# A change to a kernel

A Trainium2 kernel in raw Bass. Each change is traced through the code before it is run; then its result is given, and at the end why.

## The inputs

From the reference program:

~~~python
D_MODEL = 1024
BATCH = 1
SEQ = 256
DEPTH = 1
CHUNK = 64
HEAD_DIM = 64
N_HEADS_SB = 4
N_HEADS_CH = 8
CONV_CH = 256
CONV_WIDTH = 3
N_PREV_CHUNKS = 8
BAND = (N_PREV_CHUNKS + 1) * CHUNK
REL_CLIP = 128
Q_BLOCK = 128
D_SB = N_HEADS_SB * HEAD_DIM
D_CH = N_HEADS_CH * HEAD_DIM
D_MIX = D_SB + D_CH + CONV_CH
D_IN = 3 * D_SB + 3 * D_CH + 3 * CONV_CH
N_OUT_GROUPS = D_MIX // HEAD_DIM
D_FF = ((8 * D_MODEL // 3 + 255) // 256) * 256
EPS = 1e-6
GMLP_WIDTH = 768
GMLP_GROUPS = 4
GMLP_GROUP_DIM = GMLP_WIDTH // GMLP_GROUPS
GMLP_CHUNK = 128
HEADS_PER_GROUP = 4
DILATED_GROUPS = ((128, 1), (512, 4), (2048, 16))
N_ATTN_GROUPS = 3
N_ATTN_HEADS = N_ATTN_GROUPS * HEADS_PER_GROUP
ATTN_WIDTH = N_ATTN_HEADS * HEAD_DIM
ATTN_OUT_WIDTH = HEADS_PER_GROUP * HEAD_DIM
ATTN_BLOCK = 128
ROPE_THETA = 500000.0
ROT_DIM = HEAD_DIM // 4
N_BRANCHES = 2
IN_WIDTH = 2 * GMLP_WIDTH + 3 * ATTN_WIDTH + N_BRANCHES * D_MODEL
D_FF_2 = 2816
_drawn_inputs = setup_inputs
def setup_inputs(seed=0):
    out = dict(first_inputs(seed))
    for name, value in second_inputs(seed + 1).items():
        if name != "x":
            out[name + "_2"] = value
    return out
def setup_inputs(seed=0):
    import zlib
    import numpy as np
    out = dict(_drawn_inputs(seed))
    spreads = {}
    factors = {'q_norm_w': 4.219,
     'k_norm_w': 5.337,
     'out_norm_w': 3.388,
     'ffn_norm_w': 4.665,
     'mix_norm_g_2': 7.198,
     'gmlp_norm_g_2': 27.676,
     'ffn_norm_g_2': 16.537,
     'conv_b_2': 47.222,
     'final_norm_g_2': 8.111,
     'b_spatial_2': 3.419}
    for name, (base, spread) in spreads.items():
        noise = np.random.default_rng([zlib.crc32(name.encode()), seed]).standard_normal(out[name].shape)
        drawn = base * np.exp(spread * noise) if base else spread * noise
        out[name] = __import__('jax').numpy.asarray(drawn.astype(out[name].dtype))
    for name, factor in factors.items():
        out[name] = (out[name] * factor).astype(out[name].dtype)
    return out
~~~

## The kernel

This version passes the check below. Parts that the changes do not touch are left out, as marked.

~~~python
import concourse.bass as bass
from concourse import mybir
import numpy as np
F32 = mybir.dt.float32
F32R = mybir.dt.float32r
I32 = mybir.dt.int32
ALU = mybir.AluOpType
ACT = mybir.ActivationFunctionType
AX = mybir.AxisListType
D = 1024
FF = 2816
NF = FF // 128
KT = D // 128
EPS = 1e-6
# ... lines 15 to 18 left out
UNIT = 1024
XT = 264
# ... lines 21 to 26 left out
V_ON, V_QK, V_CW, V_GG, V_C2, V_CB, V_N = 0, 8, 10, 16, 22, 88, 110
# ... lines 28 to 57 left out
        units.append([(name, k, c0, 128) for k in range(KT)])
    def groups(name, cols):
        for c0, w in cols:
# ... lines 61 to 74 left out
    for c0 in CONV_COLS:
# ... lines 76 to 93 left out
class Queue:
    def __init__(self, sem):
        self.sem, self.count, self.ops, self.seen = sem, 0, [], {}
    def wait(self, *tokens):
        for sem, value in tokens:
            if self.seen.get(sem.name, 0) < value:
                self.seen[sem.name] = value
                self.ops.append((None, sem, value))
    def __call__(self, fn, *tokens, inc=True):
        self.wait(*tokens)
        self.ops.append([fn, inc])
        if inc:
            self.count += 1
            return (self.sem, self.count)
    def mark(self):
        if not self.ops[-1][1]:
            self.ops[-1][1] = True
            self.count += 1
        return (self.sem, self.count)
    def dma(self, sem, value, fn, *tokens):
        self.wait(*tokens)
        self.ops.append((fn, sem))
        return (sem, value)
    def play(self, eng):
        for op in self.ops:
            if op[0] is None:
                eng.wait_ge(op[1], op[2])
            elif op[1] is True:
                op[0](eng).then_inc(self.sem, 1)
# ... lines 123 to 126 left out
def two_block_program(nc, T, out):
    units = weight_units()
    NU = len(units)
    NR, NH, LA = 4, 7, 5
    def at(off, name, shape, dt=F32):
        return nc.alloc_sbuf_tensor_at(name, shape, dt, offset=off)
    class Arena:
        def __init__(self, lo, hi=229360):
# ... lines 135 to 144 left out
    M = Arena(16512)
    vec = M("vec", [128, V_N])
# ... lines 147 to 162 left out
    xb_h, xb_l = xb[:, :, 0, :], xb[:, :, 1, :]
# ... lines 164 to 172 left out
    pb = [nc.alloc_psum_tensor(f"bank{i}", [128, 512], F32) for i in range(8)]
    def semaphore(name):
        return nc.alloc_semaphore(f"s_{name}")
    sraw = [semaphore(f"raw{i}") for i in range(NR)]
    P, A, V, G = [Queue(semaphore(n)) for n in ("pe", "act", "dve", "pool")]
    S = Queue(None)
    def mm(o, l, r, start, stop, *w, inc=False):
        return P(lambda e: e.matmul(o, l, r, start=start, stop=stop), *w, inc=inc)
# ... lines 181 to 184 left out
    def tr(o, i):
        P(lambda e: e.transpose(o, i, ident[:, :]), id_tok, inc=False)
    def act(o, i, f, *w, **kw):
        return A(lambda e: e.activation(o, i, f, **kw), *w)
    def copy(o, i, *w, **kw):
        return act(o, i, ACT.Copy, *w, **kw)
    def vcopy(o, i, *w):
        return V(lambda e: e.tensor_copy(o, i), *w)
    def tt(q, o, a, b, op, *w):
        return q(lambda e: e.tensor_tensor(out=o, in0=a, in1=b, op=op), *w)
    def ts(q, o, a, s1, s2, op0, op1, *w):
        if op1 is None:
            return q(lambda e: e.tensor_scalar(o, a, s1, None, op0=op0), *w)
        return q(lambda e: e.tensor_scalar(o, a, s1, s2, op0=op0, op1=op1), *w)
    def stt(o, a, s, b, op0, op1, *w):
        return V(lambda e: e.scalar_tensor_tensor(out=o, in0=a, scalar=s, in1=b, op0=op0, op1=op1), *w)
    def rsum(o, i, *w):
        return V(lambda e: e.tensor_reduce(o, i, AX.X, ALU.add), *w)
    def reciprocal(o, i, *w):
        return V(lambda e: e.reciprocal(o, i), *w)
    def low(o, src, hi, *w):
        return tt(V, o, src, hi.bitcast(F32), ALU.subtract, *w)
    def low_gain(o, src, gain, hi, *w):
        return stt(o, src, gain, hi.bitcast(F32), ALU.mult, ALU.subtract, *w)
    def memset(o, v, *w):
        return G(lambda e: e.memset(o, v), *w)
    def select(o, pattern, op, fill, base, cm, *w):
        return G(lambda e: e.affine_select(out=o, in_=o, compare_op=op, fill=fill, base=base,
                                           pattern=pattern, channel_multiplier=cm), *w)
    def inv_sqrt(o, i, n, *w):
        return tt(G, o, i, half[:, 0:n], ALU.pow, half_tok, *w)
    def flat(ap):
        return ap.rearrange("p a b -> p (a b)")
    def by64(ap):
        return ap.rearrange("p (g d) -> p g d", d=64)
    def over64(ap):
        return ap.unsqueeze(2).broadcast_to([128, ap.shape[1], 64])
    weights = {"split": 0, "load": 0, "unit": 0, "hold": False}
# ... lines 223 to 234 left out
    def load_unit(u):
        c, o = u // 2, slice(u % 2 * UNIT, u % 2 * UNIT + UNIT)
        raw_tok[u] = S.dma(semaphore(f"unit{u}"), 16, lambda e: e.dma_start(raw[c][:, o], T["w"][c - 2][:, o]))
        weights["load"] = c + 1
    def split_half(u, i):
        o = slice(i * 512, i * 512 + 512)
        src = first[:, 2 * u + i, XT:XT + 512]
        h, l = whi[u][:, o], wlo[u][:, o]
        whi_tok[u, i] = copy(h, src, first_tok[2 * u + i])
        wlo_tok[u, i] = wlo_tok[u] = low(l, src, h, whi_tok[u, i])
        weights["split"] = u + 1
    def split_to(u):
        while weights["split"] <= min(u, NU - 1) and not weights["hold"]:
            n = weights["split"]
# ... lines 249 to 251 left out
            src = raw[c % NR][:, (n % 2) * UNIT:(n % 2 + 1) * UNIT]
            h, l = whi[n % NH][:, :], wlo[n % NH][:, :]
            used_before = [wfree[n - NH]] if n >= NH else []
            whi_tok[n] = copy(h, src, raw_tok[n], *used_before)
            wlo_tok[n] = low(l, src, h, whi_tok[n])
            weights["split"] += 1
# ... lines 258 to 263 left out
    def later(fn):
        pending.append(fn)
# ... lines 266 to 270 left out
    def unit(u):
        split_to(u + LA)
        run_pending()
        P.wait(wlo_tok[u])
        return whi[u % NH], wlo[u % NH]
    def release(u):
        wfree[u] = P.mark()
        return wfree[u]
    bank_free = {i: [] for i in range(8)}
    def token_unit(u, ts_, xh, xl, banks, ready):
        h, l = unit(u)
        w = units[u][0][3]
        for t in ts_:
            for i, (_, k, _, _) in enumerate(units[u]):
# ... lines 285 to 287 left out
    def feature_unit(u, bank, x, ready):
        h, l = unit(u)
        for k in range(KT):
            mm(pb[bank][:, :], h[:, k * 128:k * 128 + 128], flat(x[:, k, :, :]), k == 0, False,
               *(bank_free[bank] if k == 0 else []), *ready(k))
        for k in range(KT):
            mm(pb[bank][:, 0:256], l[:, k * 128:k * 128 + 128], x[:, k, 0, :], False, k == KT - 1)
        return release(u)
    def join(o, bank, p, *w):
        a = copy(o, pb[bank][:, 256:512], p, *w)
        v = tt(V, o, pb[bank][:, 0:256], o, ALU.add, a)
        bank_free[bank] = [v]
        return v
    acc_tok = {}
    def out_unit(u, ts_, lh, ll, first, last, *w, halves=(0, 1)):
        h, l = unit(u)
        for t in ts_:
            for hf in halves:
# ... lines 306 to 309 left out
                if last:
                    acc_tok[t, hf] = P.mark()
# ... lines 312 to 318 left out
    def add_norm(t, slot, name, to):
        sqs = []
        for hf in range(2):
            bank = 4 + 2 * t + hf
            c = slice(hf * 512, hf * 512 + 512)
            v = tt(V, xres[:, t, c], pb[bank][:, :], xres[:, t, c], ALU.add, acc_tok[t, hf], *norm_tok["x"])
            bank_free[bank] = [v]
            sqs.append(act(to[:, c], xres[:, t, c], ACT.Square, v, *norm_tok[f"xn{hf}"], scale=1.0 / 32,
                           accum_out=ss[:, 2 * t + hf:2 * t + hf + 1]))
        norm_tok["x"] = [sqs[1]]
        g = ts(G, mean[:, t:t + 1], ss[:, 2 * t:2 * t + 1], ss[:, 2 * t + 1:2 * t + 2], EPS, ALU.add, ALU.add, sqs[1])
        g = inv_sqrt(rstd[:, t:t + 1], mean[:, t:t + 1], 1, g)
        for hf in range(2):
            c = slice(hf * 512, hf * 512 + 512)
            norm_tok[t, hf] = stt(to[:, c], xres[:, t, c], rstd[:, t:t + 1], gains[slot][:, c], ALU.mult, ALU.mult,
                                  g, gain_tok[name])
    def norm_transposes(t, dh, dl):
        for hf in range(2):
            bank = 2 + hf
            P.wait(norm_tok[t, hf], *bank_free[bank])
            for i in range(4):
                c = hf * 512 + i * 128
                tr(pb[bank][:, i * 128:i * 128 + 128], xn[:, c:c + 128])
            p = P.mark()
            norm_tok[f"xn{hf}"] = [p]
            src = pb[bank][:, :].rearrange("p (k t) -> p k t", k=4)
            oh = dh[:, 4 * hf:4 * hf + 4, t * 128:t * 128 + 128]
            ol = dl[:, 4 * hf:4 * hf + 4, t * 128:t * 128 + 128]
            a = copy(oh, src, p, *norm_tok["dst"])
            v = low(ol, src, oh, a)
# ... lines 349 to 352 left out
    def held_out(held, slot, name, dst):
        n = len(held)
        for i, (u, lh, ll, w) in enumerate(held):
            weights["hold"] = i >= n - 2
            out_unit(u, (0,), lh, ll, False, i == n - 1, *w)
        if dst is None:
            return last_out(held, slot, name)
        add_norm(0, slot, name, xn)
        for i, (u, lh, ll, w) in enumerate(held):
            if i == n - 1 and dst is not None:
# ... lines 363 to 369 left out
    def last_out(held, slot, name):
        gain = gains[slot]
        def squares(t, n, c, *w):
            return act(junk[:, c], xres[:, t, c], ACT.Square, *w, scale=1.0 / 32, accum_out=ss[:, n:n + 1])
        v, sqs = [], []
        for hf in range(2):
            c = slice(hf * 512, hf * 512 + 512)
            v.append(tt(V, xres[:, 0, c], pb[4 + hf][:, :], xres[:, 0, c], ALU.add, acc_tok[0, hf], *norm_tok["x"]))
            sqs.append(squares(0, hf, c, v[hf]))
        for hf in range(2):
            c = slice(hf * 512, hf * 512 + 512)
            product = tt(V, xn[:, c], xres[:, 0, c], gain[:, c], ALU.mult, v[hf], gain_tok[name], *norm_tok[f"xn{hf}"])
        g = ts(G, mean[:, 0:1], ss[:, 0:1], ss[:, 1:2], EPS, ALU.add, ALU.add, *sqs)
        g = inv_sqrt(rstd[:, 0:1], mean[:, 0:1], 1, g)
        for hf in range(2):
            c = slice(hf * 512, hf * 512 + 512)
            norm_tok[0, hf] = copy(xn[:, c], xn[:, c], g, product, scale=rstd[:, 0:1])
        sqs, v = [], []
        for n, (bank, c0, c1) in enumerate(((6, 0, 512), (7, 512, 768), (0, 768, 1024))):
            c = slice(c0, c1)
            for i, (u, lh, ll, w) in enumerate(held):
                h, l = unit(u)
                mm3(pb[bank][:, 0:c1 - c0], lh[:, 128:256], ll[:, 128:256], h[:, c], l[:, c], n == 2 and i == 0,
                    i == HOLD - 1, *(bank_free[bank] if n == 2 else []), *w)
            added = slice(c0, D) if n == 1 else c
            v.append(tt(V, xres[:, 1, added], pb[bank][:, 0:added.stop - c0], xres[:, 1, added], ALU.add, P.mark(),
                        *norm_tok["x"]))
            if n < 2:
                sqs.append(squares(1, 2 + n, c, v[n]))
                tt(V, last[:, c], xres[:, 1, c], gain[:, c], ALU.mult, v[n])
            else:
                most = ts(G, ss[:, 5:6], ss[:, 2:3], ss[:, 3:4], EPS, ALU.add, ALU.add, *sqs)
                total = V(lambda e: e.tensor_tensor_reduce(
                    junk[:, c], xres[:, 1, c], xres[:, 1, c], 1.0 / D, ss[:, 5:6], ALU.mult, ALU.add, mean[:, 1:2]),
                    v[n], most)
                product = tt(V, last[:, c], xres[:, 1, c], gain[:, c], ALU.mult)
        g = inv_sqrt(rstd[:, 1:2], mean[:, 1:2], 1, total)
        norm_tok[1, 0] = ts(V, last[:, 0:LAST], last[:, 0:LAST], rstd[:, 1:2], None, ALU.mult, None, g, product)
        norm_tok[1, 1] = copy(last[:, LAST:D], last[:, LAST:D], g, product, scale=rstd[:, 1:2])
    ld = {n: semaphore(n) for n in ("vec", "x", "bias", "ws", "bb", "pos")}
    first_tok = [S.dma(semaphore(f"first{k}"), 16, lambda e, k=k: e.dma_start(first[:, k, :], T["first"][k]))
                 for k in range(KT)]
    vec_tok = S.dma(ld["vec"], 16, lambda e: e.dma_start(vec[:, :], T["vec"]))
    for u in range(4, 2 * NR):
        load_unit(u)
    load_to(NR + 1)
    half_tok = memset(half[:, :], -0.5)
    one_tok = memset(ones[:, :], 1.0)
# ... lines 418 to 423 stand in the diff
    qb = N("qb", [128, 2, 512])
# ... lines 425 to 430 stand in the diff
    ktb = N("ktb", [128, 4, 256])
    bias = N("bias", [128, 8, 256])
    sbmask = N("sbmask", [128, 3, 128])
    tri_r = N("tri_r", [128, 128], F32R)
    negs_r = N("negs_r", [128, 128], F32R)
    dgr = N("dgr", [128, 2, 128])
    rbc = N("rbc", [128, 256])
    r2bc = N("r2bc", [128, 256])
    wk_at = (N.lo + 511) // 512 * 512
# ... lines 440 to 449 stand in the diff
    den = N("den", [128, 16])
    rden = N("rden", [128, 16])
    cva = at(qb_at, "cva", [128, 2, 256])
    cvh = at(qb_at + 2048, "cvh", [128, 2, 256])
    cvy = at(kb_at, "cvy", [128, 2, 256])
    g = memset(tri[:, :], -1.0)
    g = select(tri[:, :], [[-1, 128]], ALU.is_gt, 0.0, 0, 1, g)
# ... lines 457 to 462 stand in the diff
    g = tt(G, qkg[:, :], vec[:, V_QK:V_QK + 1], vec[:, V_QK + 1:V_QK + 2], ALU.mult, vec_tok)
    qkg_tok = ts(G, qkg[:, :], qkg[:, :], 0.125, None, ALU.mult, None, g)
    P.wait(one_tok)
    for _ in range(WARM):
        mm(pb[6][:, 0:128], ones[:, :], ones[:, :], True, True)
    A(lambda e: e.preload_act_table_set("natural_log_exp_and_others"), inc=False)
    xtok, xhi_tok = {}, {}
    for k in range(KT):
        x, gn = first[:, k, 0:256], first[:, k, 256:257]
        xhi_tok[k] = copy(xa_h[:, k, :], x, first_tok[k], scale=gn)
        xtok[k] = low_gain(xa_l[:, k, :], x, gn, xa_h[:, k, :], xhi_tok[k])
        split_half(k // 2, k % 2)
    def first_group(w, banks):
        for k in range(KT):
            u, o = k // 2, slice(k % 2 * 512, k % 2 * 512 + 512)
            h, l = whi[u][:, o], wlo[u][:, o]
            parts = ((xa_h, h, (xhi_tok[k], whi_tok[u, k % 2])), (xa_l, h, (xtok[k],)), (xa_h, l, (wlo_tok[u, k % 2],)))
            for i, (x, m, toks) in enumerate(parts):
                for t in range(2):
                    mm(pb[banks[t]][:, :], x[:, k, t * 128:t * 128 + 128], m, k == 0 and i == 0, k == KT - 1 and i == 2, *toks)
            if k % 2 == 1:
                release(u)
                split_to(LA + 1)
    def square_sum(i):
        k = 4 * i
        a = act(xsq[:, k:k + 4, :], first[:, k:k + 4, 0:256], ACT.Square)
        v = tt(V, xsq[:, k:k + 2, :], xsq[:, k:k + 2, :], xsq[:, k + 2:k + 4, :], ALU.add, a)
        return tt(V, xsq[:, k, :], xsq[:, k, :], xsq[:, k + 1, :], ALU.add, v)
    sq_tok = []
    split_to(4)
    for i in range(2):
        sq_tok.append(square_sum(i))
    sq_tok.append(tt(V, xsq[:, 0, :], xsq[:, 0, :], xsq[:, 4, :], ALU.add, *sq_tok))
    split_to(LA + 1)
    def rms_1():
        P.wait(sq_tok[2], one_tok)
        for t in range(2):
            mm(pb[7][:, t:t + 1], xsq[:, 0, t * 128:t * 128 + 128], ones[:, 0:1], True, True)
        v = ts(V, mean[:, 0:2], pb[7][:, 0:2], 1.0 / D, EPS, ALU.mult, ALU.add, P.mark())
        bank_free[7] = [v]
        return inv_sqrt(rstd[:, 0:2], mean[:, 0:2], 2, v)
    sb = {}
    def sb_transposes():
        P.wait(*sb["qk"])
        for half_, bank in ((0, 4), (1, 5)):
            for b in range(2):
                for t in range(2):
                    c, i = b * 256 + t * 128, half_ * 256 + b * 128
                    tr(pb[bank][:, c:c + 128], qa[:, t, i:i + 128])
            p = P.mark()
            if half_ == 0:
                sb["qT"] = copy(flat(qta[:, :, :]), pb[bank][:, :], p, scale=0.125)
                bank_free[bank] = [sb["qT"]]
            else:
                sb["kT"] = vcopy(flat(kta[:, :, :]), pb[bank][:, :], p)
                bank_free[bank] = [sb["kT"]]
    def sb_scores(b):
        scored = []
        for i in range(2):
            q, k, bank = qta[64 * i:64 * i + 64, b, :], kta[64 * i:64 * i + 64, b, :], 4 + i
            mm(pb[bank][:, 0:256], k[:, 0:128], q, True, True, sb["qT"], sb["kT"], *bank_free[bank])
            scored.append(mm(pb[bank][:, 256:384], k[:, 128:256], q[:, 128:256], True, True, inc=True))
        for i in range(2):
            zm, sp, _, _ = wk[4 * i:4 * i + 4]
            v = tt(V, zm[:, :], pb[4 + i][:, 0:384], flat(sbmask[:, :, :]), ALU.add, scored[i], sbm_tok,
                   *sb.get(("out", 2 * b + i - 2), []))
            bank_free[4 + i] = [v]
            a = act(sp[:, :], zm[:, :], ACT.Abs, v)
            a = act(sp[:, :], sp[:, :], ACT.Exp, a, scale=-1.0)
            sb["sp", 2 * b + i] = act(sp[:, :], sp[:, :], ACT.Ln, a, bias=1.0)
        for i in range(2):
            zm, sp, L, gm = wk[4 * i:4 * i + 4]
            sb["L", 2 * b + i] = stt(L[:, :], zm[:, :], 0.0, sp[:, :], ALU.max, ALU.add, sb["sp", 2 * b + i])
            sb["g", 2 * b + i] = stt(gm[:, :], zm[:, :], 0.0, sp[:, :], ALU.min, ALU.subtract)
    def sb_parts(b):
        for i in range(2):
            h, L = 2 * b + i, wk[4 * i + 2]
            sb["Lh", h] = copy(L_h[i][:, :], L[:, :], sb["L", h], sb["g", h])
        for i in range(2):
            h, L = 2 * b + i, wk[4 * i + 2]
            sb["Ll", h] = low(L_l[i][:, :], L[:, :], L_h[i][:, :], sb["Lh", h])
    def sb_after(b):
        for i in range(2):
            h, gm, bank = 2 * b + i, wk[4 * i + 3], 4 + i
            o, hi, lo = pb[bank], L_h[i], L_l[i]
            mm(o[:, 0:384], tri_r[:, :], hi[:, :], True, False, sb["Lh", h], tri_tok, neg_tok, *bank_free[bank])
            mm(o[:, 128:256], negs_r[:, :], hi[:, 256:384], False, False)
            mm(o[:, 0:384], tri_r[:, :], lo[:, :], False, False, sb["Ll", h])
            p = mm(o[:, 128:256], negs_r[:, :], lo[:, 256:384], False, True, inc=True)
# ... lines 552 to 598 stand in the diff
        g = []
        def roots():
            for t in range(2):
                v = rsum(m[:, 8 * t:8 * t + 8], by64(sq[t][:, :]), a[t])
                sq_free[t] = [v]
            g.append(inv_sqrt(r, m, 16, ts(G, m, m, EPS, None, ALU.add, None, v)))
        def scaled():
            return [tt(V, by64(x[:, t, :]), by64(x[:, t, :]), over64(r[:, 8 * t:8 * t + 8]), ALU.mult, *g)
                    for t in range(2)]
        return roots, scaled
    def ch_transposes(src, dst, toks, what):
        P.wait(*toks)
        for hf in range(2):
            bank = 4 + hf
            P.wait(*bank_free[bank])
            for b in range(2):
                for t in range(2):
                    c, i = b * 256 + t * 128, (2 * hf + b) * 128
                    tr(pb[bank][:, c:c + 128], src[:, t, i:i + 128])
            p = P.mark()
            d = flat(dst[:, 2 * hf:2 * hf + 2, :])
            if what == "qT":
                ch[what, hf] = copy(d, pb[bank][:, :], p, qkg_tok, scale=qkg[:, 0:1])
            else:
                ch[what, hf] = vcopy(d, pb[bank][:, :], p)
            bank_free[bank] = [ch[what, hf]]
    def ch_score(h):
        b, p0, bank, s = h // 2, 64 * (h % 2), 4 + h % 2, wk[h % 4]
        used_before = ch["T", h - 4] if h >= 4 else sb["out", 2] + sb["out", 3]
        q, k = qtb[p0:p0 + 64, b, :], ktb[p0:p0 + 64, b, :]
        mm(pb[bank][:, 0:256], q[:, 128:256], k, True, True, ch["qT", b // 2], ch["kT", b // 2], *bank_free[bank])
        p = mm(pb[bank][:, 256:384], q[:, 0:128], k[:, 0:128], True, True, inc=True)
        for c0, c1, m0, t in ((0, 256, 0, 1), (256, 384, 128, 0)):
            i = (h // 4) * 8 + t * 4 + h % 4
            v = V(lambda e, c0=c0, c1=c1, m0=m0, i=i: e.tensor_tensor_reduce(
                s[:, c0:c1], pb[bank][:, c0:c1], bias[:, h, m0:256], -1.0, BIG, ALU.add, ALU.min,
                nmx[:, i:i + 1]), p, bias_tok, *used_before)
# ... lines 636 to 660 stand in the diff
        v = tt(V, cvh[:, ft, :], cvh[:, ft, :], r2bc[:, :], ALU.mult, v, cv["r2bc"])
        w = [vec[:, V_CW + ft * 3 + j:V_CW + ft * 3 + j + 1] for j in range(3)]
        v = ts(V, cvy[:, ft, :], cvh[:, ft, :], w[2], None, ALU.mult, None, v)
        v = stt(cvy[:, ft, 1:256], cvh[:, ft, 0:255], w[1], cvy[:, ft, 1:256], ALU.mult, ALU.add, v)
        v = stt(cvy[:, ft, 2:256], cvh[:, ft, 0:254], w[0], cvy[:, ft, 2:256], ALU.mult, ALU.add, v)
        cv["y", ft] = tt(V, cvy[:, ft, :], cvy[:, ft, :], rbc[:, :], ALU.mult, v)
    def conv_unit(n):
        bank, ft = n % 2, n // 2 if n < 4 else n - 4
        p = feature_unit(next_units(1)[0], bank, xa, lambda k: [])
        if n in (0, 2):
            join(cva[:, ft, :], bank, p)
        elif n in (1, 3):
            v = join(cvh[:, ft, :], bank, p)
            cv["h", ft] = v
        else:
            v = join(cvh[:, ft, :], bank, p, cv["y", ft])
            cv["out"] = tt(V, cvy[:, ft, :], cvh[:, ft, :], cvy[:, ft, :], ALU.mult, v)
    def rstd_rows():
        for t in range(2):
            v = ts(V, dgr[:, t, :], ident[:, :], rstd[:, t:t + 1], -1.0, ALU.mult, ALU.mult, id_tok, *rstd_tok)
        parts = []
        def split():
            parts.append(copy(dgr_h[:, :], flat(dgr[:, :, :]), v))
            parts.append(low(dgr_l[:, :], flat(dgr[:, :, :]), dgr_h[:, :], parts[0]))
        later(split)
        def rows():
            P.wait(*parts, neg_tok, *bank_free[7])
            mm(pb[7][:, 0:256], negs_r[:, :], dgr_h[:, :], True, False)
            mm(pb[7][:, 0:256], negs_r[:, :], dgr_l[:, :], False, True)
            a = copy(rbc[:, :], pb[7][:, 0:256], P.mark())
            bank_free[7] = [a]
            cv["r2bc"] = act(r2bc[:, :], rbc[:, :], ACT.Square, a)
        return rows
    def group_1(i, dst):
        w = GROUPS_1[i][1]
        banks = (2 * (i % 2), 2 * (i % 2) + 1)
        for u in next_units(w // 128):
# ... lines 698 to 704 left out
            if i == 1 and not rstd_tok:
                rstd_tok.append(rms_1())
                sb["qk"] = [ts(V, qa[:, t, :], qa[:, t, :], rstd[:, t:t + 1], None, ALU.mult, None, group_tok[0][t],
                               *rstd_tok) for t in range(2)]
            if u == weights["unit"] - 1:
                toks = []
                for t in range(2):
                    scaled = {"scale": rstd[:, t:t + 1]} if i else {}
                    a = copy(dst[:, t, 0:w], pb[banks[t]][:, 0:w], p, *rstd_tok, **scaled)
                    bank_free[banks[t]] = [a]
                    toks.append(a)
                group_tok[i] = toks
            yield
    group_tok = {}
    rstd_tok = []
    for _ in group_1(0, qa):
        pass
    for _ in group_1(1, va):
        pass
    sb["v"] = group_tok[1]
    spread = rstd_rows()
    bias_ld = S.dma(ld["bias"], 16, lambda e: e.dma_start(bias[:, :, :], T["bias"]))
    bias_tok = memset(bias[0:64, :, 192:256], -BIG, bias_ld)
    for n, _ in enumerate(group_1(2, qb)):
        if n == 0:
            sb_transposes()
        elif n == 1:
            sb_scores(0)
            later(lambda: sb_parts(0))
    q_roots, q_scaled = head_norm(qb, group_tok[2], 0)
    q_roots()
    for n, _ in enumerate(group_1(3, kb)):
        if n == 0:
            spread()
# ... lines 739 to 745 stand in the diff
            qn = q_scaled()
    k_roots, k_scaled = head_norm(kb, group_tok[3], 1)
    for n, _ in enumerate(group_1(4, vb)):
        if n == 0:
# ... lines 750 to 830 stand in the diff
        arena = Arena(phase)
        hh = [arena(f"hh{name}{i}", [128, 256], F32R) for i in range(6)]
        hl = [arena(f"hl{name}{i}", [128, 256], F32R) for i in range(6)]
        hx = [arena(f"hx{name}{i}", [128, 256]) for i in range(2)]
        ga = [arena(f"ga{name}{i}", [128, 256]) for i in range(2)]
        ux = [arena(f"ux{name}{i}", [128, 512]) for i in range(2)]
        uf = arena(f"uf{name}", [128, 4, 256])
        gr = [arena(f"gr{name}{i}", [128, 256]) for i in range(2)] if activation is conv_gelu else ga
        plan = [(what, f, next_units({"up": 4, "gu": 2, "g": 1, "dn": 1}[what])) for what, f in ffn_steps()]
        done, htok, utok, g_tok, x_tok, finish_gate = {}, {}, [], {}, {}, {}
        def gate(f, p):
            v = join(gr[f % 2][:, :], gate_bank(f), p)
            later(lambda: gate_after(f, v))
        def gate_after(f, v):
            g_tok[f], finish_gate[f] = activation(f, ga[f % 2], gr[f % 2], v)
            if f < 4:
                later(lambda: product(f, uf[:, f, :], *utok))
        def up(f, p):
            g = finish_gate[f]()
            v = join(hx[f % 2][:, :], gate_bank(f) + 1, p, htok[f - 2])
            x_tok[f] = tt(V, hx[f % 2][:, :], hx[f % 2][:, :], ga[f % 2][:, :], ALU.mult, v, g)
            later(lambda: split_product(f))
        def product(f, u, *w):
            g = finish_gate[f]()
            x_tok[f] = tt(V, hx[f % 2][:, :], u, ga[f % 2][:, :], ALU.mult, g, *w)
            split_product(f)
        def split_product(f):
            x, h, l = hx[f % 2][:, :], hh[f % 6][:, :], hl[f % 6][:, :]
            a = copy(h, x, x_tok[f], *([done[f - 6]] if f >= 6 else []))
            htok[f] = low(l, x, h, a)
# ... lines 861 to 863 left out
        def down(f):
            return hh[f % 6], hl[f % 6], [htok[f]]
        def ready(k, t=1):
            return [norm_tok["T", t, k // 4]]
        def up_transposes():
            for i in range(2):
                P.wait(*xtoks, *bank_free[i])
                for f in range(2):
                    for t in range(2):
                        c = f * 256 + t * 128
                        tr(pb[i][:, c:c + 128], ux[t][:, (2 * i + f) * 128:(2 * i + f) * 128 + 128])
                utok.append(copy(flat(uf[:, 2 * i:2 * i + 2, :]), pb[i][:, :], P.mark()))
                bank_free[i] = [utok[i]]
        us, xtoks = plan[0][2], []
        for t in range(2):
            for n, u in enumerate(us):
# ... lines 880 to 884 left out
            xtoks.append(copy(ux[t][:, :], pb[t][:, :], P.mark()))
# ... lines 886 to 905 left out
    def conv_gelu(f, g, raw_g, v):
        w = [vec[:, V_C2 + 3 * f + j:V_C2 + 3 * f + j + 1] for j in range(3)]
        a = act(g[:, :], raw_g[:, :], ACT.Identity, v, scale=w[2], bias=vec[:, V_CB + f:V_CB + f + 1])
        v = stt(g[:, 1:256], raw_g[:, 0:255], w[1], g[:, 1:256], ALU.mult, ALU.add, a)
        v = stt(g[:, 2:256], raw_g[:, 0:254], w[0], g[:, 2:256], ALU.mult, ALU.add, v)
# ... lines 911 to 922 left out
    G.wait(*after_mix)
    ws_tok = select(ws[:, :, :], [[0, 4], [1, 128]], ALU.is_ge, 0.0, 0, -1, ws_ld)
    g = G(lambda e: e.iota(dist_i[:, :], [[-1, 256]], base=128, channel_multiplier=1))
    g = G(lambda e: e.tensor_copy(dist[:, :], dist_i[:, :]), g)
    memset(dmask[:, 0, :], 0.0)
    for i, step in ((1, 4.0), (2, 16.0)):
        r = ts(G, rnd[:, :], dist[:, :], 1.0 / step, MAGIC, ALU.mult, ALU.add, g)
        r = ts(G, rnd[:, :], rnd[:, :], MAGIC, step, ALU.subtract, ALU.mult, r)
        r = tt(G, rnd[:, :], rnd[:, :], dist[:, :], ALU.subtract, r)
        r = ts(G, rnd[:, :], rnd[:, :], 0.0, -BIG, ALU.is_equal, ALU.mult, r)
        g = ts(G, dmask[:, i, :], rnd[:, :], BIG, None, ALU.add, None, r)
# ... lines 934 to 938 left out
    def step(o, a, s1, s2, op0, op1=None, *w):
        return ts(G, o, a, s1, s2, op0, op1, *w, (G.sem, G.count))
    def plus(o, a, b, op=ALU.add):
        return tt(G, o, a, b, op, (G.sem, G.count))
    def nearest(o, a, scale):
        step(o, a, scale, MAGIC, ALU.mult, ALU.add)
# ... lines 945 to 948 left out
    G(lambda e: e.tensor_copy(posf, pos_i[:, :]), pos_tok)
# ... lines 950 to 958 left out
    parts = ((m1, 8), (h0, 16), (h1, 24))
    step(big, m1, 0.0, None, ALU.mult)
    step(small, m1, 0.0, None, ALU.mult)
    for b, v in parts:
        hi, lo = split_angle(v)
        take(big, big, b, -hi)
        take(small, small, b, -lo)
# ... lines 966 to 980 left out
    ang_tok = [step(c_, c_, TWO_PI / 4, None, ALU.add)]
    def sines(f):
        if f == 12:
            a = act(rope[:, :, 0, :].rearrange("p t i -> p i t"), ang[:, 1, :].rearrange("p (i t) -> p i t", t=2),
                    ACT.Sin, *ang_tok)
            rope_tok.append(a)
            a = act(rope[:, :, 1, :].rearrange("p t i -> p i t"), ang[:, 0, :].rearrange("p (i t) -> p i t", t=2),
                    ACT.Sin)
            rope_tok.append(a)
    rope_tok = []
    ffn(xa, silu, 1, "mix_norm_g_2", (xb_h, xb_l), sines)
    load_gain(1, "final_norm_g_2", norm_tok[1, 0], norm_tok[1, 1])
    qtok = at(xa_at, "qtok", [128, 2, 768])
    ktok = at(xa_at + 6144, "ktok", [128, 2, 768])
    N = Arena(C.lo)
    qt = N("qt", [128, 6, 256])
    kt = N("kt", [128, 6, 256])
    sc = [N(f"sc{i}", [128, 768]) for i in range(2)]
    pt = [N(f"pt{i}", [128, 768]) for i in range(2)]
    K = Arena(C.lo)
# ... lines 1001 to 1005 left out
    N.lo = max(N.lo, K.lo)
# ... lines 1007 to 1018 left out
    def group_2(i, dst, c0, func=ACT.Copy):
# ... lines 1020 to 1022 left out
        if i == 0:
            for n, u in enumerate(us):
                if n == 3:
                    norm_transposes(1, xb_h, xb_l)
                token_unit(u, (0,), xb_h, xb_l, banks, ready_x)
        for u in us:
            token_unit(u, (1,) if i == 0 else (0, 1), xb_h, xb_l, banks, ready_x)
            p = release(u)
            if u == us[-1]:
                done[i] = []
                for t in range(2):
                    a = act(dst[:, t, c0:c0 + w], pb[banks[t]][:, 0:w], func, p)
                    bank_free[banks[t]] = [a]
                    done[i].append(a)
            yield
    rotated = []
    def rotate(x, toks, h0=0, h1=12):
        n, r = h1 - h0, list(rotated)
        for t in range(2):
            x3 = by64(x[:, t, :])[:, h0:h1, :]
# ... lines 1043 to 1045 left out
            for j, (a, b) in enumerate(((x1, cos), (x2, sin), (x1, sin), (x2, cos))):
                g = tt(G, m[j], a, b, ALU.mult, *toks, *rope_tok, *r)
            tt(G, x1, m[0], m[1], ALU.subtract, g)
            g = tt(G, x2, m[2], m[3], ALU.add)
# ... lines 1050 to 1052 left out
    def qk_transposes(src, dst, b, bank, toks, scale):
        P.wait(*toks, *bank_free[bank])
        for i in range(2):
            for t in range(2):
                tr(pb[bank][:, i * 256 + t * 128:i * 256 + t * 128 + 128], src[:, t, (b + i) * 128:(b + i) * 128 + 128])
# ... lines 1058 to 1062 left out
        bank_free[bank] = [r]
# ... lines 1064 to 1066 left out
    def dl_scores(m):
# ... lines 1068 to 1076 left out
        for i in range(2):
            s, b0, b1, n = sc[i], 4 + 2 * i, 5 + 2 * i, 2 * m + i
            m0, m1 = dmin[:, 2 * n:2 * n + 1], dmin[:, 2 * n + 1:2 * n + 2]
            den, inv = dden[:, n:n + 1], drec[:, n:n + 1]
# ... lines 1081 to 1094 left out
        for i in range(2):
            a, den, inv = dl["e", m, i]
            v = reciprocal(inv, den, a)
            dl["p", m, i] = ts(V, sc[i][:, 0:3 * w], sc[i][:, 0:3 * w], inv, None, ALU.mult, None, v)
    def dl_probs(m):
        t = STEPS[m][1]
        nb = 6 if t else 3
        for i in range(2):
            P.wait(dl["p", m, i])
            for bank, b0, b1 in ((4 + 2 * i, 0, min(nb, 4)), (5 + 2 * i, 4, nb)):
                if b0 >= b1:
                    continue
                P.wait(*bank_free[bank])
# ... lines 1108 to 1127 left out
    def dl_finish():
        o, src = xa_h[:, 6:8, :], pb[3][:, :].rearrange("p (k t) -> p k t", k=2)
        a = copy(o, src, *dl["out", 3])
        branch_tok.append(low(xa_l[:, 6:8, :], src, o, a))
        bank_free[3] = [branch_tok[-1]]
# ... lines 1133 to 1142 left out
    def token_mix(i, toks):
        bank = 4 + i
        P.wait(ws_tok, *toks, *bank_free[bank])
# ... lines 1146 to 1156 left out
    def token_gelu(i):
        pair = flat(uT[:, 2 * i:2 * i + 2, :])
        gelu_tok[i] = act(pair, pair, ACT.Gelu, u_tok[i])
    def token_read(i):
        bank, y = 4 + i, yy[i]
# ... lines 1162 to 1166 left out
        bank_free[bank] = [v]
# ... lines 1168 to 1171 left out
    def token_split(i):
        o, src = xa_h[:, 2 * i:2 * i + 2, :], yy[i][:, :].rearrange("p (k t) -> p k t", k=2)
# ... lines 1174 to 1179 left out
    for i, (dst, c0) in enumerate(((qtok, 0), (qtok, 512))):
# ... lines 1181 to 1229 left out
        later(lambda i=i: token_read(i))
    for i in range(2):
        later(lambda i=i: token_product(i))
# ... lines 1233 to 1247 left out
    def merge(d):
        u = next_units(1)[0]
        h, l = unit(u)
        P.wait(*branch_tok)
# ... lines 1252 to 1282 left out
    for t in range(2):
        for hf in range(2):
            c = slice(hf * 512, hf * 512 + 512) if t == 0 else (slice(0, LAST), slice(LAST, D))[hf]
            s = semaphore(f"out{t}{hf}")
            src = (xn if t == 0 else last)[:, c]
            ends.append((A if t == 1 and hf == 1 else S).dma(
                s, 16, lambda e, src=src, t=t, c=c: e.dma_start(out[:, t, c], src), norm_tok[t, hf]))
    S.wait(*ends)
# ... lines 1291 to 1308 left out
def host_layout(I):
# ... lines 1310 to 1315 left out
        for name, k, c0, n in pieces:
# ... lines 1317 to 1329 left out
    vec = np.concatenate([tiles(I["out_norm_w"][0]), qk, taps1,
# ... lines 1331 to 1359 left out
~~~

## The check

Each version is built for the chip and then run in the instruction-level simulator with its race detector on. The run must end, and the outputs must be finite and agree with the reference within bounds. A version can fail by a data race, a semaphore race, a deadlock, NaN or inf, wrong values, a read of memory that it has not written, or a refusal by the build. The simulator fills memory that was never written with NaN and refuses most reads of bytes that still belong to an earlier tile. The race detector takes semaphore waits and drains, with what follows from them, as order. Queue order serves between TensorE's matmuls and transposes, except in the row-tile case below; on another engine it does not order a compute instruction's write after an earlier compute instruction's read, whatever the distance. It also counts as data races, when nothing orders them, two engines on one PSUM bank and 32-partition quadrant, reads included; two matmuls from different row tiles of one tiling mode into one bank and quadrant; and two Pool instructions in which different Q7 cores both read or both write the same 16 partitions, the cores being counted from each operand's start partition. A wait on an engine's compute instruction covers its earlier compute instructions. Most reads of SBUF or PSUM bytes last written under another tensor's name are refused, padding included.

## Change 1, to the kernel above

~~~diff
--- before.py
+++ after.py
@@ -418,6 +418,7 @@
     g = memset(ident[:, :], 0.0)
     id_tok = select(ident[:, :], [[-1, 128]], ALU.not_equal, 1.0, 0, 1, g)
     N = Arena(phase)
+    qa_at = N.lo
     qa = N("qa", [128, 2, 512])
     va = N("va", [128, 2, 256])
     qb_at = N.lo
@@ -425,6 +426,7 @@
     kb_at = N.lo
     kb = N("kb", [128, 2, 512])
     vb = N("vb", [128, 2, 512])
+    qta_at = N.lo
     qta = N("qta", [128, 2, 256])
     kta = N("kta", [128, 2, 256])
     qtb = N("qtb", [128, 4, 256])
@@ -440,10 +442,13 @@
     tri, negs = [at(wk_at + 512 * i, n, [128, 128]) for i, n in enumerate(("tri", "negs"))]
     wk = [N(f"wk{i}", [128, 384]) for i in range(8)]
     L_h, L_l = [[at(wk_at + (4 * i + j) * 1536, f"L{j}{i}", [128, 384], F32R) for i in range(2)] for j in range(2)]
+    blk = at(wk_at + 1024, "blk", [128, 128])
     dgr_h, dgr_l = [at(N.lo + 1024 * i, f"dgr{p}", [128, 256], F32R) for i, p in enumerate("hl")]
     yt = [N(f"yt{i}", [128, 512]) for i in range(2)]
     sq = [N(f"sq{i}", [128, 512]) for i in range(2)]
-    st = N("st", [128, 4, 16])
+    blk_r = N("blk_r", [128, 128], F32R)
+    eps = N("eps", [128, 1])
+    parts_sq = [[at(o + 2048 * j, f"sq{p}{o}", [128, 512], F32R) for j, p in enumerate("hl")] for o in (qa_at, qta_at)]
     hst = N("hst", [128, 2, 2, 16])
     qkg = N("qkg", [128, 1])
     nmx = N("nmx", [128, 16])
@@ -457,6 +462,11 @@
     tri_tok = G(lambda e: e.tensor_copy(tri_r[:, :], tri[:, :]), g)
     g = memset(negs[:, :], -1.0)
     neg_tok = G(lambda e: e.tensor_copy(negs_r[:, :], negs[:, :]), g)
+    memset(blk[:, :], 0.0)
+    memset(blk[0:64, 0:64], 1.0, (G.sem, G.count))
+    g = memset(blk[64:128, 64:128], 1.0)
+    blk_tok = G(lambda e: e.tensor_copy(blk_r[:, :], blk[:, :]), g)
+    eps_tok = memset(eps[:, :], EPS)
     g = memset(sbmask[:, :, :], 0.0)
     select(sbmask[:, 0, :], [[1, 128]], ALU.is_gt, -BIG, 0, -1, g)
     sbm_tok = select(sbmask[:, 2, :], [[1, 128]], ALU.is_gt, -BIG, 0, -1)
@@ -552,47 +562,49 @@
             v = tt(V, gm[:, :], o[:, 0:384], gm[:, :], ALU.add, p, sb["g", h])
             bank_free[bank] = [v]
             sb["w", h] = act(gm[:, :], gm[:, :], ACT.Exp, v)
-    def sb_out(h):
-        gm = wk[4 * (h % 2) + 3]
-        c = slice(h * 64, h * 64 + 64)
-        o0, o1 = pb[7][:, h * 64:h * 64 + 64], pb[7][:, 256 + h * 64:256 + h * 64 + 64]
-        mm(o0, gm[:, 0:128], va[:, 0, c], True, True, sb["w", h], *sb["v"], *bank_free[7])
-        mm(o1, gm[:, 128:256], va[:, 0, c], True, False)
-        sb["out", h] = [mm(o1, gm[:, 256:384], va[:, 1, c], False, True, inc=True)]
+    def sb_out(b):
+        for k in range(2):
+            for i in range(2):
+                h, gm = 2 * b + i, wk[4 * i + 3]
+                o = pb[7][64 * i:64 * i + 64, 256 * b + 128 * k:256 * b + 256]
+                mm(o, va[:, k, h * 64:h * 64 + 64], gm[:, 256 * k:256 + 128 * k], k == 0, k == 1,
+                   sb["w", h], *sb["v"], *bank_free[7])
+        sb["out", 2 * b] = sb["out", 2 * b + 1] = [P.mark()]
     finishes = [0]
-    sq_free, ytok = {0: [], 1: []}, {}
-    def finish(bank, kt, ptok, den_col=None, den_tok=None):
+    set_free, ytok = {0: [], 1: []}, {}
+    def finish(y, ybank, kt, ytoks, sbank):
         n = finishes[0]
         finishes[0] += 1
-        y, s2, m8, r8 = yt[n % 2], sq[n % 2], st[:, n, 0:8], st[:, n, 8:16]
-        src, stok = pb[bank][:, :], ptok
-        if den_tok is not None:
-            stok = tt(V, by64(y[:, :]), by64(src), over64(rden[:, den_col:den_col + 8]), ALU.mult, ptok, den_tok)
-            src = y[:, :]
-        g, v = [], []
-        def roots():
-            a = act(s2[:, :], src, ACT.Square, stok, *sq_free[n % 2], scale=0.125)
-            sums = rsum(m8, by64(s2[:, :]), a)
-            sq_free[n % 2] = [sums]
-            g.append(inv_sqrt(r8, m8, 8, ts(G, m8, m8, EPS, None, ALU.add, None, sums)))
+        f, (h, l), z = sq[n % 2], parts_sq[n % 2], yt[n % 2]
+        parts, summed = [], []
+        def squares():
+            a = act(f[:, :], y, ACT.Square, *ytoks, *set_free[n % 2], *sq_free[n % 2], scale=0.125)
+            parts.append(copy(h[:, :], f[:, :], a))
+            parts.append(low(l[:, :], f[:, :], h[:, :], parts[0]))
+        def sums():
+            P.wait(*parts, blk_tok, *bank_free[sbank])
+            mm(pb[sbank][:, :], blk_r[:, :], h[:, :], True, False)
+            mm(pb[sbank][:, :], blk_r[:, :], l[:, :], False, True)
+            summed.append(P.mark())
         def scaled():
-            v.append(tt(V, by64(y[:, :]), by64(src), over64(r8), ALU.mult, *g, stok))
-        def transposed():
-            P.wait(*v)
+            a = act(f[:, :], pb[sbank][:, :], ACT.Ln, *summed, eps_tok, bias=eps[:, 0:1])
+            bank_free[sbank] = [a]
+            a = act(f[:, :], f[:, :], ACT.Exp, a, scale=-0.5)
+            v = []
             for b in range(2):
-                for t in range(2):
-                    c, i = b * 256 + t * 128, t * 256 + b * 128
-                    tr(pb[bank][:, c:c + 128], y[:, i:i + 128])
-            p = P.mark()
-            gn = [vec[:, V_ON + kt + b:V_ON + kt + b + 1] for b in range(2)]
-            for b in range(2):
-                a = copy(xb_h[:, kt + b, :], pb[bank][:, b * 256:b * 256 + 256], p, scale=gn[b])
-            for b in range(2):
-                ytok[kt + b] = low_gain(xb_l[:, kt + b, :], pb[bank][:, b * 256:b * 256 + 256], gn[b],
-                                        xb_h[:, kt + b, :], a)
-            bank_free[bank] = [ytok[kt + 1]]
-        return roots, scaled, transposed
-    ch = {}
+                c = slice(b * 256, b * 256 + 256)
+                v.append(stt(z[:, c], y[:, c], vec[:, V_ON + kt + b:V_ON + kt + b + 1], f[:, c], ALU.mult, ALU.mult,
+                             a, *ytoks))
+            if ybank is not None:
+                bank_free[ybank] = v
+            return v
+        def split(v):
+            src, o = z[:, :].rearrange("p (k t) -> p k t", k=2), xb_h[:, kt:kt + 2, :]
+            a = copy(o, src, *v)
+            ytok[kt] = ytok[kt + 1] = low(xb_l[:, kt:kt + 2, :], src, o, a)
+            set_free[n % 2] = [a, ytok[kt]]
+        return squares, sums, scaled, split
+    ch, sq_free = {}, {0: [], 1: []}
     def head_norm(x, toks, n):
         m, r = hst[:, n, 0, :], hst[:, n, 1, :]
         a = [act(sq[t][:, :], x[:, t, :], ACT.Square, toks[t], *sq_free[t], scale=0.125) for t in range(2)]
@@ -636,25 +648,40 @@
             ch["e", h] = act(s[:, c0:c1], s[:, c0:c1], ACT.Exp, v, bias=nmx[:, i:i + 1], scale=-1.0,
                              accum_out=den[:, i:i + 1])
         bank_free[bank] = [v]
+    def ch_scores(h):
+        ch_score(h)
+        ch_score(h + 1)
+        later(lambda: ch_norm(h))
+    def ch_norm(h):
+        g, r = h // 4, h % 4
+        pair = [x[:, :].rearrange("p (g t h) -> p g t h", g=2, t=2)[:, g, :, r:r + 2] for x in (rden, den)]
+        v = reciprocal(*pair, ch["e", h], ch["e", h + 1])
+        for i in range(2):
+            s = wk[r + i]
+            for c, t in ((slice(0, 256), 1), (slice(256, 384), 0)):
+                one = rden[:, g * 8 + t * 4 + r + i:g * 8 + t * 4 + r + i + 1]
+                ch["e", h + i] = ts(V, s[:, c], s[:, c], one, None, ALU.mult, None, v)
     def ch_probs(h):
+        ch_prob(h)
+        ch_prob(h + 1)
+    def ch_prob(h):
         bank, s, pt = 6 + h % 2, wk[h % 4], wk[4 + h % 4]
         used_before = ch["out", h - 4] if h >= 4 else sb["out", 2] + sb["out", 3]
         P.wait(ch["e", h], *bank_free[bank])
-        for i in range(3):
-            tr(pb[bank][:, i * 128:i * 128 + 128], s[:, i * 128:i * 128 + 128])
+        for c, i in enumerate((2, 0, 1)):
+            tr(pb[bank][:, c * 128:c * 128 + 128], s[:, i * 128:i * 128 + 128])
         p = P.mark()
         ch["T", h] = [p]
         ch["pT", h] = copy(pt[:, :], pb[bank][:, 0:384], p, *used_before)
         bank_free[bank] = [ch["pT", h]]
     def ch_out(h):
-        bank, pt, c, o = 2 + h // 4, wk[4 + h % 4], slice(h * 64, h * 64 + 64), (h % 4) * 64
-        o0, o1 = pb[bank][:, o:o + 64], pb[bank][:, 256 + o:256 + o + 64]
-        mm(o1, pt[:, 0:128], vb[:, 0, c], True, False, ch["pT", h], *ch["v"], *bank_free[bank])
-        mm(o1, pt[:, 128:256], vb[:, 1, c], False, True)
-        ch["out", h] = [mm(o0, pt[:, 256:384], vb[:, 0, c], True, True, inc=True)]
-    def ch_finish(g):
-        v = V(lambda e: e.reciprocal(rden[:, g * 8:g * 8 + 8], den[:, g * 8:g * 8 + 8]), ch["e", 4 * g + 3])
-        return finish(2 + g, 2 + 2 * g, ch["out", 4 * g + 3][0], 8 * g, v)
+        bank, c0 = 2 + h // 4, 256 * (h // 2 % 2)
+        for k in range(2):
+            for i in range(2):
+                v, pt = vb[:, k, (h + i) * 64:(h + i) * 64 + 64], wk[4 + (h + i) % 4]
+                mm(pb[bank][64 * i:64 * i + 64, c0 + 128 * k:c0 + 256], v, pt[:, 256 * k:256 + 128 * k], k == 0, k == 1,
+                   ch["pT", h + i], *ch["v"], *bank_free[bank])
+        ch["out", h] = ch["out", h + 1] = [P.mark()]
     cv = {}
     def conv_taps(ft):
         v = tt(V, cvh[:, ft, :], cvh[:, ft, :], cva[:, ft, :], ALU.mult, cv["h", ft])
@@ -739,7 +766,6 @@
             sb_after(0)
         elif n == 1:
             sb_out(0)
-            sb_out(1)
             sb_scores(1)
             later(lambda: sb_parts(1))
         elif n == 2:
@@ -750,81 +776,61 @@
             sb_after(1)
             k_roots()
         elif n == 1:
-            sb_out(2)
-            sb_out(3)
-            sb_roots, sb_scaled, sb_finish = finish(7, 0, sb["out", 3][0])
-            sb_roots()
+            sb_out(1)
+            sb_squares, sb_sums, sb_scaled, sb_split = finish(pb[7][:, :], 7, 0, sb["out", 3], 6)
+            sb_squares()
             ch_transposes(qb, qtb, qn, "qT")
         elif n == 2:
             kn = k_scaled()
         else:
-            sb_scaled()
+            sb_sums()
             ch_transposes(kb, ktb, kn, "kT")
+    later(lambda: later(lambda v=sb_scaled(): sb_split(v)))
     ch["v"] = group_tok[4]
     norm_tok["x"] = [S.dma(ld["x"], 16, lambda e: e.dma_start(xres[:, :, :], T["x"]), *rstd_tok)]
     load_gain(0, "ffn_norm_w")
     load_gain(1, "mix_norm_g_2")
     conv_unit(0)
-    sb_finish()
-    ch_score(0)
-    ch_score(1)
+    ch_scores(0)
     conv_unit(1)
-    ch_probs(0)
-    ch_probs(1)
-    ch_score(2)
-    ch_score(3)
+    ch_scores(2)
     conv_taps(0)
     conv_unit(2)
+    ch_probs(0)
+    ch_scores(4)
+    conv_unit(3)
     ch_out(0)
-    ch_out(1)
     ch_probs(2)
-    ch_probs(3)
-    ch_score(4)
-    ch_score(5)
-    conv_unit(3)
-    ch_out(2)
-    ch_out(3)
-    ch_roots, ch_scaled_0, ch_finish_0 = ch_finish(0)
-    later(ch_roots)
-    ch_probs(4)
-    ch_probs(5)
-    ch_score(6)
-    ch_score(7)
+    ch_scores(6)
     conv_taps(1)
     conv_unit(4)
+    ch_out(2)
+    squares_0, sums_0, scaled_0, split_0 = finish(pb[2][:, :], 2, 2, ch["out", 2], 0)
+    squares_0()
+    ch_probs(4)
+    conv_unit(5)
     ch_out(4)
-    ch_out(5)
     ch_probs(6)
-    ch_probs(7)
-    conv_unit(5)
-    ch_scaled_0()
-    ch_out(6)
-    ch_out(7)
-    ch_roots, ch_scaled_1, ch_finish_1 = ch_finish(1)
-    later(ch_roots)
+    sums_0()
+    later(lambda: split_0(scaled_0()))
     us = next_units(KT)
     def mix_1(k):
         return us[k], xb_h[:, k, :], xb_l[:, k, :], [ytok[k]]
+    cv_squares, cv_sums, cv_scaled, cv_split = finish(flat(cvy[:, :, :]), None, 6, [cv["out"]], 1)
+    later(cv_squares)
     for k in range(KT - HOLD):
         u, lh, ll, w = mix_1(k)
         out_unit(u, (0, 1), lh, ll, k == 0, False, *w)
         release(u)
         if k == 0:
-            ch_finish_0()
-            P.wait(cv["out"], *bank_free[1])
-            for t in range(2):
-                for ft in range(2):
-                    c = t * 256 + ft * 128
-                    tr(pb[1][:, c:c + 128], cvy[:, ft, t * 128:t * 128 + 128])
-            cv_roots, cv_scaled, cv_finish = finish(1, 6, P.mark())
-            later(cv_roots)
+            ch_out(6)
+            squares_1, sums_1, scaled_1, split_1 = finish(pb[3][:, :], 3, 4, ch["out", 6], 0)
+            squares_1()
         elif k == 1:
-            ch_scaled_1()
-        elif k == 2:
-            ch_finish_1()
-            cv_scaled()
-        elif k == 3:
-            cv_finish()
+            sums_1()
+            cv_sums()
+            later(lambda: later(lambda v=scaled_1(): split_1(v)))
+            later(lambda: later(lambda v=cv_scaled(): cv_split(v)))
     held_out([mix_1(k) for k in range(KT - HOLD, KT)], 0, "ffn_norm_w", (xa_h, xa_l))
     def ffn(x, activation, slot, name, dst, between=lambda f: None):
         xh, xl = x[:, :, 0, :], x[:, :, 1, :]
~~~

### Trace

1. Hunks in order.
- `qa_at` and `qta_at` record arena offsets.
- `blk` sits at `wk_at + 1024`. `blk_r` (512 B) and `eps` (4 B) are new, and `st` (256 B) goes. `parts_sq` gives two F32R pairs of 2 x 2048 B, over `qa` and over `qta`/`kta`.
- Pool builds `blk`, `blk_r` and `eps`.
- `sb_out(b)` writes bank 7 feature-major through 64-column tiles. `finish` becomes squares, sums, scaled, split, with sums in banks 6, 0, 1, 0.
- `ch_scores`/`ch_norm` normalise probabilities before the transposes. `ch_prob` reorders blocks, and `ch_out` writes banks 2 and 3 feature-major.
- The driver is reordered, and the convolution's transposes disappear.

2. Pool constants. `memset(blk[:, :], 0.0)` is followed by `memset(blk[0:64, 0:64], 1.0, (G.sem, G.count))`, whose count is taken after the first memset, so it waits for it. The third, at `blk[64:128, 64:128]`, counts cores from partition 64, so cores 0-3 rewrite what cores 4-7 zeroed. Does anything order the two? The wait precedes it on the Pool queue, so yes. The second and third touch different partitions. `blk_r`'s copy waits for the third, which covers the second. `blk` takes bytes 1024 to 1536 from `wk_at`, after `tri` and `negs`. Later `zm` writes there wait on `sbm_tok`, a later Pool instruction than the copy.

3. Aliased sets. Set 0 takes 4096 B, the size of `qa` `[128, 2, 512]`; set 1 takes `qta` plus `kta`, 2048 B each. Last reads of `qa` are PE transposes, and of `qta`/`kta` the PE scores. Set 0's first Square waits on `sb["out", 3]`, and set 1's on `ch["out", 2]`, both later PE marks. `copy(h...)` and `low(l...)` follow that Square by tokens. Every read under the new names follows a write under them.

4. `sb_out`. For b=0, k=0: `va[:, 0, h*64..]` (M=64) against `gm[:, 0:256]` into columns 0:256, start. For k=1: `gm[:, 256:384]` into 128:256, stop. The widths agree, and `gm` holds k0/q0, k0/q1, k1/q1, so token columns match. Does a start destroy a neighbour? i=0 touches quadrants 0-1 and i=1 quadrants 2-3, and the PSUM page of the Trainium skill makes the cleared region bank by quadrants written. b=1's starts clear bits only of b=0's finished sums. These are column tiles with one common row tile, in disjoint partitions, so the row-tile rule does not bite. Feature is 128b+64i+d, which is head order. `P.mark()` falls on a matmul.

5. Reuse of `wk` for b=1: `sb.get(("out", 2 * b + i - 2), [])` finds lists set by `sb_out(0)` just before. The V wait there also covers the later `gm` write on V.

6. `finish` arithmetic and operands. Square with 0.125 gives x²/64; `blk_r` sums 64 partitions; Ln with bias `eps`, then Exp at -0.5, is the inverse root. `stt` has one PSUM input (`y`), an SBUF scalar and `f` in SBUF, all from partition 0. The F32R operands are written as F32R by `copy`, `low` and the Pool copy.

7. Does Ln overwrite `f` while the split still reads it? `P.wait(*parts, ...)` precedes the sums, and Ln waits `*summed`; both readers, ACT copy and V subtraction, are therefore covered. Exp waits on Ln, and the `stt` reads wait on Exp. `eps_tok` is waited too.

8. Numbering: sb is n=0, the first ch group 1, the convolution 2 (its `finish` is called before the loop), the second ch group 3. Set 0 is reused by the convolution: `set_free[0]` is set by `sb_split`, run during early conv units. Set 1 is reused by `squares_1`, called after `out_unit` k=0, whose pending list ran `split_0`. `set_free` holds the split's copy and subtraction, which follow the `stt` reads of `f` and the PE reads of `h` and `l`. The older reader of `sq`, `head_norm`, is met through `sq_free`; `k_roots` ran at n==0, before `sb_squares`.

9. Softmax. `(g t h)` with g=2, t=2 indexes g*8+t*4+h, the index `ch_score` uses. `ch_norm(0)` waits on the Exp tokens of heads 0 and 1; each ACT token covers that head's earlier Exp. The scalings wait on the reciprocal by token. Columns 0:256 take t=1, 256:384 take t=0, as the scores are laid out. `ch_norm` replaces `ch["e", h]` with the V token: norm(0) runs in conv 1, norm(2) in conv 2, norm(4) in conv 3, norm(6) in conv 4, each before its `ch_probs`.

10. Block order: transposes take (2, 0, 1), so `pt` holds k0/q0, k0/q1, k1/q1, exactly what `pt[:, 256*k:256+128*k]` expects. `ch_scores(4)` needs `ch["T", 0]`: `ch_probs(0)` stands just before. `ch_scores(6)` needs T 2 and 3: `ch_probs(2)`. `ch_probs(4)` needs out 0 and `ch_probs(6)` out 2; both come earlier. Columns 0 and 256 of banks 2 and 3, partitions 64i, give features for tiles 2-3 and 4-5.

11. Banks. Bank 6: `sb_sums`, then Ln sets `bank_free[6]` in conv 0's pending run, before `ch_prob(0)`. Bank 7: the two `stt` tokens are set in the same run, before `ch_prob(1)`. Bank 0: `sums_0` waits conv 4's join, and `sums_1` at k==1 waits `scaled_0`'s Ln, issued at k=0. Bank 1: `cv_sums` waits conv 5's join. In bank 2, ACT's Square and V's reads are ordered through Exp.

12. Could a token be missing or a cycle form? `ytok[2]` and `[3]` appear at k=0's pending run. For 4 to 7, the outer lambdas run at k=2 and the splits at latest at k=3. `run_pending` and `HOLD` are left out; the removed `elif k == 3: cv_finish()` had to run before the held list, so at least four trips exist. PE sums wait only on ACT, V and Pool work issued earlier, and each scaled follows its sums. `ch_out(6)` waits on copies of transposes already issued. No cycle.

13. Phase reuse: FFN tiles over `qa`'s offset are written after PE work that waited on `ytok`, which follows the last reads of `z`, `f` and `eps`. `after_mix` is left out. Space grows by roughly 260 bytes; the total cannot be formed.

14. Weighing: no fault was found. The riskiest new access is `parts_sq` over `qa` and `qta`, closed by `act(f[:, :], y, ACT.Square, *ytoks, *set_free[n % 2], ...)`. Next comes the 64-column tiling in banks 7, 2 and 3, closed by disjoint quadrants. Small doubts remain over unseen arena space and `run_pending`. The forecast is that the version will pass.

Verdict before the run: it passes the check (chance of passing: 84 in 100).

### Result

The version passed the check. It also gave the right result on a Trainium2 chip.

## Why change 1 passed

A near version failed with a data race:

~~~text
RaceCondition: Single-core race (core 0)
WRITE(sq0_122) without proper synchronization with prior op READ(sq0_122) which is DVE instruction #69, but this WRITE is only synchronized with DVE instructions through #68.
Prior Instruction I-5804 : DVE TensorReduce out=[dt.float32@hst_130_set+32:[[64, 128], [1, 8]]] in=[dt.float32@sq0_122_set:[[512, 128], [64, 8], [1, 64]]] op=AluOpType.add axis=AxisListType.X  update:S[s_dve]++1
Current Instruction I-4602 : ACT Activation wait:S[s_pe]>=30 out=[dt.float32@sq0_122_set:[[512, 128], [1, 512]]] in=[dt.float32@bank7_set:[[512, 128], [1, 512]], 0, 0.125, 0] func=ActivationFunctionType.Square  update:S[s_act]++1
~~~

From that version to this one:

~~~diff
--- before.py
+++ after.py
@@ -579,5 +579,5 @@
         parts, summed = [], []
         def squares():
-            a = act(f[:, :], y, ACT.Square, *ytoks, *set_free[n % 2], scale=0.125)
+            a = act(f[:, :], y, ACT.Square, *ytoks, *set_free[n % 2], *sq_free[n % 2], scale=0.125)
             parts.append(copy(h[:, :], f[:, :], a))
             parts.append(low(l[:, :], f[:, :], h[:, :], parts[0]))
~~~

The tightest place is `sq[n % 2]`, shared by two users. `head_norm` writes it on ScalarE and VectorE's `rsum` reads it; then `finish` takes the same tile as `f` and ScalarE's Square overwrites it. In the kernel before the change both users kept one list, `sq_free`, so the Square waited for the last reduction. The change gives `finish` its own `set_free`, empty at the first two uses, so at the first of them only `*sq_free[n % 2]` in `squares` still carries the wait on `head_norm`.

The near version lacks just that term. Its message names `READ(sq0_122)` by a `TensorReduce` into `hst_130_set+32`: the first half of `k_roots`, since `head_norm(kb, group_tok[3], 1)` takes the second block of `hst`. The later write is the Square of `bank7` with scale 0.125, that is `sb_squares`. Its only printed wait is `S[s_pe]>=30`, and ScalarE is known to be ordered with DVE only through #68, one short of #69. The TensorE token in `ytoks` says nothing of that reduction.

The deciding rule, from the check's text and the message, is that a write after another engine's read needs a semaphore wait covering that read. `k_roots()` is called before `sb_squares()`, so `sq_free[0]` already holds the token. Whether the second set would also race without the term is not run.

The trace in hindsight. Step 8 decided it: "The older reader of `sq`, `head_norm`, is met through `sq_free`; `k_roots` ran at n==0, before `sb_squares`", which is the pair in the near message.

No step that decides the run is false. Step 6's "one PSUM input (`y`)" does not hold for the convolution, whose `y` is `flat(cvy[:, :, :])` in SBUF; no `stt` has more than one PSUM input. Recounted: 4096 B for set 0, 2 x 2048 B for set 1, sum banks 6, 0, 1, 0.

Step 14 ranks the `parts_sq` alias first and elides `*sq_free[n % 2]` from its quote, so the tightest wait goes unranked. Step 12's "at least four trips exist" infers the left-out `HOLD`; its timing and step 11's rest on the left-out body of `run_pending`. Step 13 leaves `after_mix` and the space total open. The pass settles these for this build.

To carry over. When a change gives one user of a shared scratch tile its own list of release tokens, check that its first write still waits for the other user's last read on another engine.
